# A change to a kernel

A Trainium2 kernel in Tile for eight cores. Each change is traced through the code before it is run; then its result is given, and at the end why.

## The inputs

From the reference program:

~~~python
D_MODEL = 1024
BATCH = 1
SEQ = 512
DEPTH = 2
N_HEADS = 8
Q_LORA = 256
KV_LORA = 128
QK_NOPE = 64
QK_ROPE = 32
QK_DIM = QK_NOPE + QK_ROPE
V_DIM = 64
ATTN_WIDTH = N_HEADS * V_DIM
ROPE_THETA = 10000.0
Q_BLOCK = 128
D_SSM = 512
GROUP_CH = 16
N_GROUPS = D_SSM // GROUP_CH
STATE = 64
DT_MIN = 0.001
DT_MAX = 0.1
D_FF = ((8 * D_MODEL + 3 * 256 - 1) // (3 * 256)) * 256
IN_COLS = Q_LORA + KV_LORA + QK_ROPE + D_SSM + 2 * D_MODEL
EPS = 1e-6
kernel_name = "mla_s5_gated_hybrid_encoder"
~~~

The reference program's inputs, by name, type and shape, before any split over the cores:

~~~text
x: bfloat16 [1, 512, 1024]
norm1_g: bfloat16 [2, 1024]
w_in: bfloat16 [2, 1024, 2976]
q_lat_g: bfloat16 [2, 256]
w_uq: bfloat16 [2, 256, 768]
kv_lat_g: bfloat16 [2, 128]
w_uk: bfloat16 [2, 128, 512]
w_uv: bfloat16 [2, 128, 512]
q_norm_g: bfloat16 [2, 96]
k_norm_g: bfloat16 [2, 96]
w_attn_up: bfloat16 [2, 512, 1024]
ssm_lam_re: bfloat16 [2, 2, 32, 64]
ssm_lam_im: bfloat16 [2, 2, 32, 64]
ssm_log_dt: bfloat16 [2, 2, 32]
ssm_b_re: bfloat16 [2, 2, 32, 64, 16]
ssm_b_im: bfloat16 [2, 2, 32, 64, 16]
ssm_c_re: bfloat16 [2, 2, 32, 16, 64]
ssm_c_im: bfloat16 [2, 2, 32, 16, 64]
ssm_d: bfloat16 [2, 512]
w_glu: bfloat16 [2, 512, 2048]
w_o: bfloat16 [2, 1024, 1024]
norm2_g: bfloat16 [2, 1024]
w_ffn_gate: bfloat16 [2, 1024, 2816]
w_ffn_up: bfloat16 [2, 1024, 2816]
w_ffn_down: bfloat16 [2, 2816, 1024]
~~~

## The kernel

This version passes the check below. Parts that the changes do not touch are left out, as marked.

~~~python
import math
from contextlib import ExitStack
import ml_dtypes
import numpy as np
import concourse.bass as bass
from concourse import mybir
ALU = mybir.AluOpType
AF = mybir.ActivationFunctionType
AX = mybir.AxisListType
BF = mybir.dt.bfloat16
F32 = mybir.dt.float32
FH = mybir.dt.float16
# ... lines 13 to 15 left out
NL = 2
SEQ = 512
FF = 352
FT = (128, 128, 96)
# ... lines 20 to 67 left out
def kernel(tc, ins, outs):
    nc = tc.nc
    V, S, T, D = nc.vector, nc.scalar, nc.tensor, nc.sync
# ... lines 71 to 82 left out
    P = InOrder()
# ... lines 84 to 89 left out
    with ExitStack() as es:
# ... lines 91 to 93 left out
        wk = es.enter_context(tc.sbuf_pool(name="wk", bufs=1))
        ps = es.enter_context(tc.psum_pool(name="ps", bufs=3))
        def mm(nm):
            return ps.tile([128, 512], F32, name=nm, tag="mm", bufs=3)
        def sm(nm, shape=(128, 512), dt=F32):
            return ps.tile(list(shape), dt, name=nm, tag="sm", bufs=3)
        def bb(nm, shape=(128, 512), dt=F32):
            return ps.tile(list(shape), dt, name=nm, tag="bb", bufs=2)
# ... lines 102 to 115 left out
        xb = cp.tile([128, 512], BF, name="xb")
# ... lines 117 to 119 left out
        S.dma_start(out=cf[:], in_=cf_d[:])
        lamin = cp.tile([16, 2, 2, 64], BF, name="lamin")
        for z, nm in enumerate(("ssm_lam_re", "ssm_lam_im")):
            S.dma_start(out=lamin[:, z], in_=ins[nm][:, :, :, :].rearrange("l d g p -> (l d g) p").unsqueeze(1).to_broadcast([16, 2, 64]))
        ldt = cp.tile([128, 16], BF, name="ldt")
        P.dma_start(out=ldt[:], in_=ins["ssm_log_dt"][:, :, :].rearrange("l d g -> (l d g)").partition_broadcast(128))
        bst = wp.tile([16, 3, 1024], BF, name="bst", tag="wfd")
        for z, nm in enumerate(("ssm_b_re", "ssm_b_im", "ssm_b_re")):
            P.dma_start(out=bst[:, z], in_=ins[nm][:, :, :, :, :].rearrange("l d g p c -> (l d g) (p c)"))
        idt = cp.tile([128, 128], BF, name="idt")
        D.dma_start(out=idt[:], in_=id_d[:])
# ... lines 131 to 146 left out
        wlat, wug, wuq, wuk, wuv, wau, wgl, wo, wfu, wfd = ({} for _ in range(10))
# ... lines 148 to 168 left out
            t = wgl[l] = wp.tile([128, 4, 256], BF, name=f"wgl{l}", tag="wgl")
# ... lines 170 to 172 left out
            t = wau[l] = wp.tile([128, 4, 128], BF, name=f"wau{l}", tag="wau")
# ... lines 174 to 178 left out
        def load_f(l):
            t = wfu[l] = wp.tile([128, 8, 2, FF], BF, name=f"wfu{l}", tag="wfu")
            r = []
            for h in range(2):
                for z, nm in enumerate(("w_ffn_gate", "w_ffn_up")):
                    wsrc = ins[nm][l].rearrange("(k p) c -> p k c", p=128)
                    for ch in range(2):
                        k0 = ch * 4 + h * 2
                        r.append(D.dma_start(out=t[:, k0:k0 + 2, z, :], in_=wsrc[:, k0:k0 + 2]))
            t = wfd[l] = wp.tile([128, 3, 1024], BF, name=f"wfd{l}", tag="wfd")
            r.append(D.dma_start(out=t[:, 0:2, :], in_=ins["w_ffn_down"][l][0:256, :].rearrange("(k p) c -> p k c", p=128)))
            r.append(D.dma_start(out=t[0:96, 2, :], in_=ins["w_ffn_down"][l][256:352, :]))
            return r
        def load_gx():
            for ch in range(2):
                D.dma_start(out=gx[ch * 64:ch * 64 + 64, :], in_=ins["norm1_g"][0:1, ch * 512:ch * 512 + 512].partition_broadcast(64))
        def load_g2():
            for n, nm in enumerate(("norm1_g", "norm2_g")):
                D.dma_start(out=g2[:, n], in_=ins[nm][:, :].rearrange("l (c f) -> c l f", c=2))
        def behind(dmas, mm_):
            for d in dmas:
                tc.add_manual_dep(d.ins, mm_.ins.name,
# ... lines 201 to 206 stand in the diff
        load_qkv(0)
        cin = cp.tile([64, 4, 3, 64], BF, name="cin")
# ... lines 209 to 215 stand in the diff
        D.dma_start(out=din[:], in_=ins["ssm_d"][:, :].rearrange("l (g c) -> (l g) c", c=16).unsqueeze(1).to_broadcast([8, 8, 16]))
        load_u(0)
        D.dma_start(out=cb[:], in_=cb_d[:])
        xr = xb
        identh = cp.tile([128, 128], FH, name="identh")
        cg = cp.tile([128, NL, 2, 32], F32, name="cg")
        sgt = cp.tile([128, NL, 2, 32], F32, name="sgt")
        def rope_tables(l):
            for z in range(2):
                P.tensor_tensor(cg[:, l, z, :], ropet[:, 0:32], qkg[:, l, z, 64:96], op=ALU.mult)
                P.tensor_tensor(sgt[:, l, z, 0:16], ropet[:, 32:48], qkg[:, l, z, 80:96], op=ALU.mult)
                P.tensor_tensor(sgt[:, l, z, 16:32], ropet[:, 48:64], qkg[:, l, z, 64:80], op=ALU.mult)
        st = {}
# ... lines 229 to 232 left out
        are = cp.tile([128, 16], F32, name="are")
        tht = cp.tile([128, 16], F32, name="tht")
        dcol = cp.tile([128, 8], F32, name="dcol")
        fl = "p a b -> p (a b)"
        sh9 = [128, 8, 9, 16]
# ... lines 238 to 281 left out
        def tab_rnd(l, E):
            turn, rnd = st["turn"], st["rnd"]
            E.tensor_scalar(rnd[:], turn[:], MAGIC, MAGIC, op0=ALU.add, op1=ALU.subtract)
            E.tensor_tensor(turn[:], turn[:], rnd[:], op=ALU.subtract)
        def tab_sin(l):
            turn, rnd = st["turn"], st["rnd"]
            sinR = st["sinR"] = cp.tile([128, 8, 64], FH, name=f"sinR{l}", tag="sinR")
            S.activation(rnd[:], turn[:], AF.Sin, scale=math.pi)
            S.activation(sinR[:], turn[:], AF.Sin, scale=s2pi)
            S.activation(rnd[:], rnd[:], AF.Square)
        def tab_cos(l):
# ... lines 293 to 295 left out
            pr = st["pr"] = cp.tile([128, 8, 9], F32, name=f"pr{l}", tag="pr")
            pi = st["pi"] = cp.tile([128, 8, 9], F32, name=f"pi{l}", tag="pi")
            V.tensor_tensor(pr[:], mag[:], cos9[:], op=ALU.mult)
            V.tensor_tensor(pi[:], mag[:], st["sin9"][:], op=ALU.mult)
        def tab_rot(l):
            cosR = st["cosR"] = cp.tile([128, 8, 64], FH, name=f"cosR{l}", tag="cosR")
            if l == 0:
                S.activation(cosR[:], st["rnd"][:], AF.Copy, scale=-2.0, bias=1.0)
            else:
                P.tensor_scalar(cosR[:], st["rnd"][:], -2.0, 1.0, op0=ALU.mult, op1=ALU.add)
# ... lines 306 to 313 left out
        def tab_b(l, E, mid=None):
            pr, pi, den = st["pr"], st["pi"], st["den"]
# ... lines 316 to 337 left out
        def tab_bb(l):
            cre, cim, cres, cims = st["coef"]
            bx, by = st["bx"][:, :, l * 8:l * 8 + 8], st["by"][:, :, l * 8:l * 8 + 8]
            s16 = [128, 16, 8]
            bb1 = st["bb1"] = cp.tile(s16, F32, name=f"bb1{l}", tag="bb1")
            bb2 = st["bb2"] = cp.tile(s16, F32, name=f"bb2{l}", tag="bb2")
            tb = cp.tile(s16, F32, name=f"tb{l}", tag="tb")
            def b3(t):
                return t[:].unsqueeze(1).to_broadcast(s16)
            V.tensor_tensor(bb1[:], bx, b3(cre), op=ALU.mult)
            V.tensor_tensor(tb[:], by, b3(cims), op=ALU.mult)
            V.tensor_tensor(bb2[:], by, b3(cres), op=ALU.mult)
            V.tensor_tensor(bb1[:], bb1[:], tb[:], op=ALU.add)
            V.tensor_tensor(tb[:], bx, b3(cim), op=ALU.mult)
            V.tensor_tensor(bb2[:], bb2[:], tb[:], op=ALU.subtract)
            V.tensor_copy(bpad[:, :, 112:128], bb1[:].rearrange("p c a -> p a c"))
        def tab_in(z):
            if z == 0:
# ... lines 356 to 361 stand in the diff
            bxy = cp.tile([128, 2, 16, 16], BF, name="bxy")
            S.copy(bxy[:].rearrange("p z c a -> p (z c a)"), pb[:].rearrange("p z c a -> p (z c a)"))
            st["bx"], st["by"] = bxy[:, 0], bxy[:, 1]
        def tab_c0():
            pc = st["pc"] = bb("pc", (128, 2, 4, 64), BF)
            for ld in range(4):
                for z in range(2):
                    T.transpose(pc[:, z, ld, :], cin[:, ld, z:z + 2, :].rearrange(fl), ident[0:64, 0:64])
        def tab_c1(nms):
            pc = st["pc"]
            for nm, z, sc in (("c1", 0, sgn2), ("c2", 1, -1.0), ("c1s", 0, -1.0), ("c2s", 1, sgn)):
                if nm in nms:
                    t = st[nm] = cp.tile([128, 16, 16], BF, name=nm)
                    S.activation(t[:].rearrange(fl), pc[:, z].rearrange(fl), AF.Copy, scale=sc)
        def tab_d():
            pcd = bb("pcd", (128, 8), BF)
            T.transpose(pcd[:], din[:].rearrange(fl), ident[0:8, 0:8])
            S.copy(dcol[:], pcd[:])
            tab_dg(0)
# ... lines 381 to 388 left out
        def tab_wb(l, z, E, ds=range(2)):
            if z == 0 and ds[0] == 0:
                st["wb"] = cp.tile([128, 8, 8, 16], FH, name=f"wb{l}", tag="wb")
            if ds[0] == 0:
                st[f"wt{z}"] = cp.tile([128, 8, 8, 16], FH, name=f"wt{z}_{l}", tag=f"wt{z}")
            t = st[f"wt{z}"]
            pw_, bb_ = ((st["pr"], st["bb1"]), (st["pi"], st["bb2"]))[z]
            for d in ds:
                ks = slice(7, None, -1) if d == 0 else slice(8, 0, -1)
                E.tensor_tensor(t[:, d * 4:d * 4 + 4], pw_[:, d * 4:d * 4 + 4, ks].unsqueeze(3).to_broadcast(s4),
                                bb_[:, :, d * 4:d * 4 + 4].rearrange("p c a -> p a c").unsqueeze(2).to_broadcast(s4), op=ALU.mult)
        def tab_wsum(l, E):
            E.tensor_tensor(st["wb"][:], st["wt0"][:], st["wt1"][:], op=ALU.add)
        def tab_s1(l):
            wb = st["wb"]
            s1 = S1[l] = cp.tile([128, 8, 192], FH, name=f"s1_{l}", tag="s1_")
            pS = bb(f"pS{l}", (128, 8, 128), FH)
            for dg in range(8):
                T.transpose(pS[:, dg, :], wb[:, dg].rearrange(fl), identh[:])
# ... lines 408 to 412 left out
            S.copy(S1[l][:, :, 128:192], st["pS"][:, :, 0:64])
        GSP = {"a": ("c1", "c2", ALU.add, GA), "b": ("c2s", "c1s")}
        def tab_gm(l, nm, z, E):
# ... lines 416 to 423 stand in the diff
            E.tensor_tensor(t[:], st[f"g{nm}0"][:], st[f"g{nm}1"][:], op=op)
        def tab_t(l, gs):
            ga = GA[l]
            if gs[0] == 0:
                st["pT"] = bb(f"pT{l}")
            pT = st["pT"]
            for g in gs:
                o = g * 128
                for ti in range(8):
                    bpf = bpad[:, g, (7 - ti) * 16:(7 - ti) * 16 + 128]
                    bpb = bpad[:, 4 + g, (7 - ti) * 16:(7 - ti) * 16 + 128]
                    T.matmul(pT[:, o + ti * 16:o + 128], lhsT=bpf, rhs=ga[:, g, 0:8 - ti, :].rearrange(fl), start=(ti == 0), stop=False)
                    if ti == 0:
                        T.matmul(pT[:, o:o + 128], lhsT=ident, rhs=dgc[:, l * 4 + g, :], start=False, stop=False)
                    T.matmul(pT[:, o:o + (ti + 1) * 16], lhsT=bpb, rhs=ga[:, 4 + g, 8 - ti:9, :].rearrange(fl), start=False, stop=(ti == 7))
        def tab_tg(l):
            tg = TG[l] = cp.tile([128, 4, 128], FH, name=f"tg{l}", tag="tg")
            S.copy(tg[:].rearrange(fl), st["pT"][:])
        def split(src, nm, tag, shape, eng=None):
            hi = wk.tile(shape, FH, name=f"{nm}hi", tag=f"{tag}hi")
            lo = wk.tile(shape, FH, name=f"{nm}lo", tag=f"{tag}lo")
            if eng is None:
                S.copy(hi[:], src)
            else:
                eng.tensor_copy(hi[:], src)
            V.tensor_tensor(lo[:], src, hi[:], op=ALU.subtract)
            return hi, lo
# ... lines 451 to 458 left out
        def spare(pt_, n):
            for _ in range(n):
                T.matmul(pt_[:, 256:512], lhsT=xb[:, 0:128], rhs=xb[:, 0:256], start=True, stop=True)
        def fill(w):
            w() if callable(w) else warm(w)
        def norm(xr, n, l, nm, prec, w=(0, 0)):
            scr = wk.tile([128, 512], BF, name=f"scr{nm}", tag="tz")
# ... lines 466 to 483 left out
            def tr(z, src, h):
                hs = slice(h * 256, h * 256 + 256)
                ov = owns[z][:].rearrange("p k r -> p (k r)")
                pt = sm(f"pt{nm}{z}{h}", (128, 256), FH)
# ... lines 488 to 498 left out
            def low():
                xl = wk.tile([128, 512], FH, name=f"xl{nm}", tag="xl")
# ... lines 501 to 512 left out
        class Deferred:
            def __init__(self, n, l, nm, rs, s_prev, base):
                self.n, self.l, self.nm = n, l, nm
                self.s = wk.tile([128, 1], F32, name=f"s{nm}", tag="dsc", bufs=2)
                if s_prev is None:
                    P.tensor_scalar_min(self.s[:], rs[:], 1.0)
                else:
                    P.tensor_scalar(self.s[:], rs[:], s_prev[:], 1.0, op0=ALU.mult, op1=ALU.min)
                self.es = wk.tile([128, 1], F32, name=f"es{nm}", tag="des", bufs=2)
                P.tensor_scalar(self.es[:], self.s[:], self.s[:], EPS, op0=ALU.mult, op1=ALU.mult)
                self.hs = wk.tile([128, 1], F32, name=f"hs{nm}", tag="dhs", bufs=2)
                P.tensor_scalar_mul(self.hs[:], self.s[:], 0.5)
                self.bs = base
            def base(self):
                self.x = wk.tile([128, 512], F32, name=f"xs{self.nm}", tag="xsc")
                S.activation(self.x[:], self.bs[:], AF.Copy, scale=self.s[:])
            def add(self, p0, p1, cs, src):
                V.scalar_tensor_tensor(self.x[p0:p1, cs], src, self.hs[p0:p1], self.x[p0:p1, cs], op0=ALU.mult, op1=ALU.add)
            def alloc(self):
                nm = self.nm
                self.own = wk.tile([128, 8, 64], FH, name=f"own{nm}", tag="own0")
# ... lines 534 to 540 stand in the diff
                V.tensor_tensor(self.own[:, ks], pt[:], gT[:, self.n, self.l, ks].unsqueeze(2).to_broadcast([128, 4, 64]), op=ALU.mult)
            def send(self):
                ov = self.own[:].rearrange("p k r -> p (k r)")
# ... lines 544 to 549 left out
            def square(self, h):
                if h == 0:
                    self.ss = wk.tile([128, 2], F32, name=f"ss{self.nm}", tag="ss2")
                scr = wk.tile([128, 256], BF, name=f"scr{self.nm}{h}", tag="tz")
                S.activation(scr[:], self.x[:, h * 256:h * 256 + 256], AF.Square, accum_out=self.ss[:, h:h + 1])
            def rms(self):
                nm = self.nm
                pss = sm(f"pss{nm}")
                for h in range(2):
                    m_ = T.matmul(pss[:, 0:1], lhsT=pair, rhs=self.ss[:, h:h + 1], start=(h == 0), stop=(h == 1))
# ... lines 560 to 590 left out
        for l in range(NL):
            prec = l == 0
            if l == 0:
# ... lines 594 to 600 stand in the diff
                for i, (kx, kw) in enumerate(ks):
                    st_, sp_ = first and i == 0, last and i == len(ks) - 1
                    T.matmul(pl[0:64, 0:256], lhsT=own[:, kx, :], rhs=wlat[l][:, kw, 0:256], start=st_, stop=sp_)
                    m_ = T.matmul(pl[64:128, 0:160], lhsT=own[:, kx, :], rhs=wlat[l][:, kw, 256:416], start=st_, stop=sp_)
                return m_
            if l == 0:
                warm(4)
# ... lines 608 to 634 stand in the diff
                return m_
            tgate, pgts = {}, {}
            def gate(z, i0=0, i1=8):
                if i0 == 0:
                    pgts[z] = (mm, sm)[z](f"pgt{l}{z}")
                for i, (kx, kw) in list(enumerate(KORD))[i0:i1]:
                    m_ = T.matmul(pgts[z][:], lhsT=wug[l][:, kw, 64 + z * 128:192 + z * 128], rhs=xk(allx, kx), start=(i == 0), stop=(i == 7))
                return m_
            def gate_t(z):
                t_ = tgate[z] = wk.tile([128, 512], FH, name=f"tg{l}{z}", tag=f"tgate{z}")
                if l == 0:
                    S.activation(t_[:], pgts[z][:], AF.Tanh, scale=0.5)
                else:
                    gs = wk.tile([128, 512], F32, name=f"gs{z}", tag="zs")
                    V.tensor_tensor(gs[:], pgts[z][:], nd.cf, op=ALU.mult)
                    S.activation(t_[:], gs[:], AF.Tanh, scale=0.5)
            def gate_u(z):
                t_ = tgate[z]
                V.tensor_scalar(t_[:], t_[:], 1.0, (1.0, 0.25)[z], op0=ALU.add, op1=ALU.mult)
            lscr = wk.tile([128, 256], BF, name=f"lscr{l}", tag="lscr")
            lss = wk.tile([128, 2], F32, name=f"lss{l}", tag="lss")
            krp = wk.tile([128, 32], F32, name=f"krp{l}", tag="krp")
            krs = wk.tile([128, 1], F32, name=f"krs{l}", tag="krs")
            lms = wk.tile([128, 2], F32, name=f"lms{l}", tag="lms")
            le = wk.tile([128, 2], F32, name=f"le{l}", tag="le")
            lrs = wk.tile([128, 2], F32, name=f"lrs{l}", tag="lrs")
            if l:
# ... lines 662 to 671 stand in the diff
            for rows, cols, n in ((slice(0, 64), slice(0, 256), 256), (slice(64, 128), slice(0, 128), 128)):
                if l == 0:
# ... lines 674 to 679 stand in the diff
                else:
# ... lines 681 to 694 stand in the diff
                plt2 = ps.tile([128, 64], FH, name=f"plu{l}{z}", tag="mm", bufs=3)
                for k in range(2):
                    T.transpose(plt[:, k], lp[0:64, k * 128:k * 128 + 128], identh[0:64, 0:64])
# ... lines 698 to 701 left out
                latTs.append(latT)
            if l == 0:
                P.tensor_scalar_mul(krp[:], krr[:], lrs[:, 0:1])
            else:
# ... lines 706 to 724 stand in the diff
            pv = sm(f"pv{l}")
            for hh in range(2):
                for z, latT in enumerate(latTs):
# ... lines 728 to 736 left out
            qst = wk.tile([128, 8], F32, name=f"qst{l}", tag="qst")
            qrs = wk.tile([128, 8], F32, name=f"qrs{l}", tag="qrs")
            qscr = wk.tile([128, 640], F32, name=f"qscr{l}", tag="zs")
# ... lines 740 to 750 stand in the diff
                tab_s1c(l)
# ... lines 752 to 758 stand in the diff
            V.reduce_sum(qst[:, 4:8], qscr[:, 384:640].rearrange("p (h d) -> p h d", h=4), axis=AX.X)
# ... lines 760 to 782 stand in the diff
                    for tau in range(8):
                        T.matmul(pug[:, g * 64:g * 64 + 64], lhsT=eg[0:64, g, (7 - tau) * 16:(7 - tau) * 16 + 128],
                                 rhs=ut[:].rearrange("p (n t) -> p t n", t=8)[:, tau, :], start=(tau == 0), stop=(tau == 7))
                return pug
            qd = F32 if prec else FH
            k1 = wk.tile([128, 4, 64], F32, name=f"k1{l}", tag="k1")
            V.tensor_tensor(k1[:], pk[:, 0:256].rearrange("p (h d) -> p h d", h=4),
                            qkg[:, l, 1, 0:64].unsqueeze(1).to_broadcast([128, 4, 64]), op=ALU.mult)
# ... lines 791 to 793 left out
            V.tensor_tensor(q1[:, :, 0:64], pqv[:, :, 0:64], qkg[:, l, 0, 0:64].unsqueeze(1).to_broadcast([128, 4, 64]), op=ALU.mult)
            kqf = {"k": wk.tile([128, 4, 96], qd, name=f"kf{l}", tag="kf"), "q": wk.tile([128, 4, 96], qd, name=f"qf{l}", tag="qf")}
            kf, qf = kqf["k"], kqf["q"]
            V.tensor_tensor(kf[:, :, 0:64], k1[:], qrs[:, 4:8].unsqueeze(2).to_broadcast([128, 4, 64]), op=ALU.mult)
            V.tensor_tensor(kf[:, :, 64:96], kr1[:].unsqueeze(1).to_broadcast([128, 4, 32]),
                            qrs[:, 4:8].unsqueeze(2).to_broadcast([128, 4, 32]), op=ALU.mult)
            kqp = {}
            def kq_split(nm):
                kqp[nm] = split(kqf[nm][:], f"{nm}f{l}", f"{nm}s", [128, 4, 96]) if prec else [kqf[nm]]
            def kq_send(nm):
                parts = kqp[nm]
                np_ = len(parts)
                ksend = wk.tile([96, 2, 4, np_, 64], FH, name=f"{nm}snd{l}", tag=f"{nm}snd")
                for y, qp in enumerate(parts):
                    pqk = sm(f"p{nm}{l}{y}", (128, 4, 2, 64), FH)
                    for j in range(4):
                        T.transpose(pqk[0:96, j].rearrange(fl), qp[:, j, :], identh[:])
# ... lines 811 to 813 left out
                    else:
                        kqp[nm + "c"] = S.copy(dst, pqk[0:96])
                kt = wk.tile([96, np_, 8, 64], FH, name=f"{nm}t{l}", tag=f"{nm}t")
                bcast(kt[:], ksend[:].rearrange("p h j z f -> p (h j) z f"), "R p S z f -> S p z R f", True, f"{nm}t")
                return kt
            pug = ssm_shuffle()
# ... lines 820 to 833 stand in the diff
            V.tensor_tensor(qtmp[:, :, 16:32], pqv[:, :, 64:80], sgt[:, l, 0, 16:32].unsqueeze(1).to_broadcast([128, 4, 16]), op=ALU.mult)
            V.tensor_tensor(q1[:, :, 64:96], q1[:, :, 64:96], qtmp[:], op=ALU.add)
# ... lines 836 to 845 stand in the diff
                    for l2 in range(NL):
# ... lines 847 to 854 stand in the diff
            for dg in range(8):
                o = slice(dg * 64, dg * 64 + 64)
                ur = ug[:, dg % 4, :] if dg < 4 else ug[:, dg % 4, ::-1]
                T.matmul(pz1[:, o], lhsT=S1[l][:, dg, 0:128], rhs=ur, start=True, stop=True)
                mpz = T.matmul(pz2[:, o], lhsT=S1[l][:, dg, 64:192], rhs=ur, start=True, stop=True)
            if l:
                qT = kq_send("q")
                mpz = gate(0, 4, 8)
            t_f = load_f(l)
            behind((t_o[2:] if l == 0 else t_br) + t_f[:8], mpz)
            cR = st["cosR"][:].rearrange(fl)
            sR = st["sinR"][:].rearrange(fl)
# ... lines 867 to 871 left out
            pSs, pes, oas, oTs = {}, {}, [], []
            def att_s(t):
                pS_ = pSs[t] = mm(f"pS_{l}{t}")
                terms = [(0, 0)] if not prec else [(0, 0), (0, 1), (1, 0)]
                for ti, (qa, ka) in enumerate(terms):
                    m_ = T.matmul(pS_[:], lhsT=qT[:, qa, 2 * t:2 * t + 2, :].rearrange(fl),
# ... lines 878 to 881 left out
            def att_x(t):
                nmx = wk.tile([128, 1], F32, name=f"nmx{l}{t}", tag="nmx", bufs=4)
                V.tensor_reduce(nmx[:], pSs[t][:], axis=AX.X, op=ALU.max, negate=True)
                pe = wk.tile([128, 512], FH, name=f"pe{l}{t}", tag="pe", bufs=3)
                sme = wk.tile([128, 1], F32, name=f"sme{l}{t}", tag="sme", bufs=4)
                S.activation(pe[:], pSs[t][:], AF.Exp, bias=nmx[:], accum_out=sme[:])
                pes[t] = [pe, sme]
            def att_n(t):
                rse = wk.tile([128, 1], F32, name=f"rse{l}{t}", tag="rse", bufs=4)
                V.reciprocal(rse[:], pes[t][1][:])
                dgs = wk.tile([128, 128], FH, name=f"dgs{l}{t}", tag="dgs", bufs=2)
                V.tensor_scalar_mul(dgs[:], ident, rse[:])
                pes[t].append(dgs)
            def att_p(t):
                pe, _, dgs = pes[t]
                pp = sm(f"pp{l}{t}")
                for kq in range(4):
                    T.matmul(pp[:, kq * 128:kq * 128 + 128], lhsT=pe[:, kq * 128:kq * 128 + 128],
                             rhs=dgs[:], start=True, stop=True)
                pes[t].append(pp)
            def att_c(t):
                pT_ = wk.tile([128, 512], FH, name=f"pT_{l}{t}", tag="pT_", bufs=2)
                S.copy(pT_[:], pes[t][3][:])
                pes[t].append(pT_)
            def att_o(t):
                po = sm(f"po{l}{t}")
                for kq in range(4):
                    T.matmul(po[0:64, 0:128], lhsT=vt[:, kq, :], rhs=pes[t][4][:, kq * 128:kq * 128 + 128],
                             start=(kq == 0), stop=(kq == 3))
                if t % 2 == 0:
                    oTs.append(wk.tile([64, 256], FH, name=f"oT{l}{t // 2}", tag="oT", bufs=2))
                oT = oTs[-1]
                V.tensor_copy(oT[:, (t % 2) * 128:(t % 2) * 128 + 128], po[0:64, 0:128])
                if t % 2:
                    oa = wk.tile([128, 4, 256], FH, name=f"oa{l}{t // 2}", tag=f"oa{t // 2}")
                    bcast(oa[:].rearrange("p j f -> p (j f)"), oT[:], "R (i j) f -> S (R i) (j f)", False, f"o{t // 2}",
                          own=oa[:], j=4, i=16)
                    oas.append(oa)
            gate(1)
# ... lines 921 to 924 left out
            V.tensor_tensor(za[:], za[:], zb[:], op=ALU.add)
            V.tensor_tensor_scan(zs[:], st["dec"][:].rearrange(fl), za[:], 0.0, op0=ALU.mult, op1=ALU.add)
            V.tensor_tensor(zc[:].rearrange(fl), zs[:], cR, op=ALU.mult)
            V.tensor_tensor(zn[:].rearrange(fl), zs[:], sR, op=ALU.mult)
            att_s(0)
            if l == 0:
                tab_t(0, range(4))
                tab_tg(0)
# ... lines 933 to 940 stand in the diff
                o = g * 64
                T.matmul(py[:, o:o + 64], lhsT=TG[l][:, g, :], rhs=ug[:, g, :], start=True, stop=False)
                for ti, (tab, zz) in enumerate(((ga, zc), (GB[(l, "b", 0)], zn), (GB[(l, "b", 1)], zn))):
                    T.matmul(py[:, o + 1:o + 64], lhsT=tab[:, g, 1:9, :].rearrange(fl), rhs=zz[:, g, 0:63], start=False, stop=False)
                    T.matmul(py[:, o:o + 63], lhsT=tab[:, 4 + g, 0:8, :].rearrange(fl), rhs=zz[:, 4 + g, 62::-1],
# ... lines 946 to 948 left out
            S.activation(y2[:], py[:, 0:256], AF.Square)
            att_x(1)
            V.tensor_scalar(y2[:], y2[:], 0.044715, 1.0, op0=ALU.mult, op1=ALU.add)
            V.tensor_tensor(y2[:], y2[:], py[:, 0:256], op=ALU.mult)
            att_n(0)
# ... lines 954 to 1021 stand in the diff
            if l + 1 < NL:
                rope_tables(l + 1)
# ... lines 1024 to 1026 left out
            pw = sm(f"pw{l}")
            for k in range(8):
                for ch in range(2):
                    mpw = T.matmul(pw[ch * 64:ch * 64 + 64, :], lhsT=mA[:, k, :], rhs=wo[l][:, k, ch * 512:ch * 512 + 512],
                             start=(k == 0), stop=(k == 7))
                    if k == 0 and ch == 0 and l + 1 < NL:
                        behind(load_lat(l + 1, 0) + load_lat(l + 1, 1), mpw)
            x2 = sp.tile([128, 512], F32, name=f"x2{l}", tag="x2")
            nf.alloc()
            for h in range(2):
                hs = slice(h * 256, h * 256 + 256)
                nf.add(0, 128, hs, pw[:, hs])
# ... lines 1039 to 1067 left out
            def up(pt_, f, z, i0, i1):
                for i, (kx, kw) in list(enumerate(KORD))[i0:i1]:
                    m_ = T.matmul(pt_[0:FT[f], :], lhsT=wfu[l][:, kw, z, f * 128:f * 128 + FT[f]], rhs=xk(allx2, kx),
                                  start=(i == 0), stop=(i == 7))
                return m_
            for f in range(2):
                for z in range(2):
                    m_ = up(pgu[f][z], f, z, 0, 4)
# ... lines 1076 to 1109 left out
            if l + 1 < NL:
                behind(load_qkv(l + 1) + load_u(l + 1) + load_gates(l + 1) + load_o(l + 1), mark0)
                tab_rot(l + 1)
                tab_dec(l + 1)
                tab_gm(l + 1, "a", 0, P)
                tab_gm(l + 1, "a", 1, P)
            f_t(1)
            f_h(1)
            pgu[2].append(mm(f"pgu{l}21"))
            up(pgu[2][1], 2, 1, 0, 8)
            f_g(2)
            if l + 1 < NL:
                tab_wb(l + 1, 0, V, (0,))
# ... lines 1123 to 1129 stand in the diff
            else:
                xr = sp.tile([128, 512], F32, name=f"xr{l + 1}", tag="xr")
            das = {}
            def down(p):
                n, c0 = p // 2, p * 256
                dp = wk.tile([128, 4, 256], FH, name=f"dp{l}{p}", tag="dp", bufs=3)
                pds = [(mm if q < 2 else bb)(f"pd{l}{p}{q}") for q in range(4)]
# ... lines 1137 to 1144 left out
                for q in range(4):
# ... lines 1146 to 1148 left out
                    else:
                        S.activation(dp[:, q], pds[q][:, 0:256], AF.Copy, scale=nf.col[:, q:q + 1])
                da = das[p] = wk.tile([128, 4, 256], FH, name=f"da{l}{p}", tag="da", bufs=3)
                bcast(da[:].rearrange(fl), dp[:].rearrange(fl), "R (S i) f -> S (R i) f", True, f"d{p}", own=da[:], i=16)
# ... lines 1153 to 1158 stand in the diff
                    nd.add(n * 64, n * 64 + 64, cs, dsum[hn, cs])
                else:
                    V.scalar_tensor_tensor(xo[hn, cs], dsum[hn, cs], 0.5, x2[hn, cs], op0=ALU.mult, op1=ALU.add)
            def fin(p):
                    n, c0 = p // 2, (p % 2) * 256
                    hn, cs = slice(n * 64, n * 64 + 64), slice(c0, c0 + 256)
# ... lines 1165 to 1167 left out
                    (D if p % 2 == 0 else S).dma_start(out=ov[p], in_=xa)
# ... lines 1169 to 1171 left out
            if not last:
                tab_wb(l + 1, 0, V, (1,))
# ... lines 1174 to 1179 left out
            dsm(0)
            down(3)
            if last:
                fin(0)
                dsm(1)
                fin(1)
                dsm(2)
                fin(2)
                dsm(3)
                fin(3)
            else:
                dsm(1)
# ... lines 1192 to 1200 stand in the diff
~~~

## The check

Each version is built for the chip and then run in the instruction-level simulator with its race detector on. The run must end, and the outputs must be finite and agree with the reference within bounds. A version can fail by a data race, a semaphore race, a deadlock, NaN or inf, wrong values, a read of memory that it has not written, or a refusal by the build. The simulator fills memory that was never written with NaN and refuses most reads of bytes that still belong to an earlier tile. Tile gives a tile its slot at its first write; tiles of one tag take their slots in the order in which the code first writes them, while other ready work may be reordered; a deadlock over slots is found when the kernel is built. The race detector takes semaphore waits and drains, with what follows from them, as order. Queue order serves between TensorE's matmuls and transposes, except in the row-tile case below; on another engine it does not order a compute instruction's write after an earlier compute instruction's read, whatever the distance. It also counts as data races, when nothing orders them, two engines on one PSUM bank and 32-partition quadrant, reads included; two matmuls from different row tiles of one tiling mode into one bank and quadrant; and two Pool instructions in which different Q7 cores both read or both write the same 16 partitions, the cores being counted from each operand's start partition. A wait on an engine's compute instruction covers its earlier compute instructions. Most reads of SBUF or PSUM bytes last written under another tensor's name are refused, padding included.

## Change 1, to the kernel above

~~~diff
--- before.py
+++ after.py
@@ -201,6 +201,7 @@
                                   mybir.DependencyInfo(mybir.DependencyClass.Sync, mybir.DependencyReason.DATA))
         load_gx()
         load_lat(0, 0)
+        pid = D.partition_id()
         load_lat(0, 1)
         D.dma_start(out=glat[0:64], in_=ins["q_lat_g"][:, :].partition_broadcast(64))
         D.dma_start(out=glat[64:128, :, 0:128], in_=ins["kv_lat_g"][:, :].partition_broadcast(64))
@@ -209,7 +210,6 @@
         din = cp.tile([8, 8, 16], BF, name="din")
         for z, nm in ((0, "ssm_c_re"), (1, "ssm_c_im"), (2, "ssm_c_re")):
             D.dma_start(out=cin[:, :, z, :], in_=ins[nm][:, :, :, :, :].rearrange("l d g c p -> (g c) (l d) p"))
-        pid = D.partition_id()
         D.dma_start(out=ropet[:], in_=rope_d[bass.ds(pid * 128, 128), :])
         D.dma_start(out=qkg[:, :, 0, :], in_=ins["q_norm_g"][:, :].partition_broadcast(128))
         D.dma_start(out=qkg[:, :, 1, :], in_=ins["k_norm_g"][:, :].partition_broadcast(128))
@@ -356,6 +356,8 @@
                 st["pb"] = bb("pb", (128, 2, 16, 16), BF)
             pb = st["pb"]
             if z < 2:
+                if z == 1:
+                    pass
                 for c in range(16):
                     T.transpose(pb[:, z, c, :], bst[:, z:z + 2, :].rearrange("a z f -> a (z f)")[:, c::16], ident[0:16, 0:16])
                 return
@@ -416,8 +418,12 @@
             t = st[f"g{nm}{z}"] = cp.tile(sh9, FH, name=f"gt{z}{nm}_{l}", tag=f"gt{z}{nm}")
             c = st[GSP[nm][z]]
             GB[(l, nm, z)] = t
-            return E.tensor_tensor(t[:], (st["pr"], st["pi"])[z][:].unsqueeze(3).to_broadcast(sh9),
-                            c[:, l * 8:l * 8 + 8].unsqueeze(2).to_broadcast(sh9), op=ALU.mult)
+            r = []
+            for ds in (slice(0, 4), slice(4, 8)) if E is P else (slice(0, 8),):
+                sh = [128, ds.stop - ds.start, 9, 16]
+                r.append(E.tensor_tensor(t[:, ds], (st["pr"], st["pi"])[z][:, ds].unsqueeze(3).to_broadcast(sh),
+                                         c[:, l * 8 + ds.start:l * 8 + ds.stop].unsqueeze(2).to_broadcast(sh), op=ALU.mult))
+            return r
         def tab_ga(l, nm, E):
             _, _, op, dst = GSP[nm]
             t = dst[l] = cp.tile(sh9, FH, name=f"g{nm}{l}", tag=f"g{nm}")
@@ -534,7 +540,7 @@
                 self.allx = [wk.tile([128, 8, 256], FH, name=f"allx{nm}{h}", tag=f"allx{h}") for h in range(2)]
             def half(self, h):
                 ks = slice(h * 4, h * 4 + 4)
-                pt = sm(f"pt{self.nm}{h}", (128, 4, 64))
+                pt = ps.tile([128, 4, 64], F32, name=f"pt{self.nm}{h}", tag="mm", bufs=3)
                 for b in range(2):
                     T.transpose(pt[:, b * 2:b * 2 + 2].rearrange("p a b -> p (a b)"),
                                 self.x[:, h * 256 + b * 128:h * 256 + b * 128 + 128], identf[:])
@@ -594,7 +600,7 @@
                 owns, allx, low, rs1 = norm(xr, 0, l, f"a{l}", prec, (3, pre0))
             else:
                 owns, allx = [nd.own], nd.allx
-            pl = sm(f"pl{l}")
+            pl = (mm if l else sm)(f"pl{l}")
             no = len(owns)
             def lat_mm(z, ks, first, last):
                 own = owns[z]
@@ -608,27 +614,25 @@
                 tr_low = low()
                 KL = sorted(KORD, key=lambda t: t[1])
                 lat_mm(0, KL, True, False)
-                tab_in(0)
                 tr_low()
-                tab_in(1)
                 tab_den(0)
                 tab_cos(0)
                 tab_dec(0)
                 nf = Deferred(1, 0, "f0", rs1, None, xr)
                 nf.base()
                 mlat = lat_mm(1, KL, False, True)
-                tab_c0()
-                tab_in(2)
-                tab_c1(("c1", "c2"))
+                tab_in(0)
                 load_g2()
                 load_gates(0)
             else:
                 nd.rms()
-                V.scalar_tensor_tensor(xr[:], dsum[:], 0.5, x2[:], op0=ALU.mult, op1=ALU.add)
                 mlat = lat_mm(0, KORD, True, True)
                 nd.factor()
+                for h in range(2):
+                    hs = slice(h * 256, h * 256 + 256)
+                    V.scalar_tensor_tensor(xr[:, hs], dsums[h][:, hs], 0.5, x2[:, hs], op0=ALU.mult, op1=ALU.add)
             t_br = load_br(l)
-            pu = None
+            pu = (mm if l else bb)(f"pu{l}")
             def u_mm(i0, i1):
                 for i, (kx, kw) in list(enumerate(KORD))[i0:i1]:
                     m_ = T.matmul(pu[0:64, :], lhsT=wug[l][:, kw, 0:64], rhs=xk(allx, kx), start=(i == 0), stop=(i == 7))
@@ -662,10 +666,6 @@
                 rsx = wk.tile([128, 1], F32, name="rsx", tag="rsx")
                 P.tensor_tensor(rsx[:], nd.rs[:], nd.rs[:], op=ALU.mult)
             krr = wk.tile([128, 32], F32, name=f"krr{l}", tag="krr")
-            for rows in (slice(64, 128), slice(0, 64)):
-                S.activation(lscr[rows, 0:128], pl[64:128, 0:128], AF.Square, scale=128 ** -0.5, accum_out=lss[rows, 1:2])
-            for rows in (slice(64, 128), slice(0, 64)):
-                S.activation(lscr[rows], pl[0:64, 0:256], AF.Square, scale=1.0 / 16, accum_out=lss[rows, 0:1])
             lat32 = wk.tile([128, 256], F32 if prec else FH, name=f"lat32{l}", tag="y2" if prec else "lath")
             if prec:
                 V.memset(lat32[64:128, 128:256], 0.0)
@@ -674,6 +674,13 @@
                     V.tensor_tensor(lat32[rows, 0:n], pl[rows, cols], glat[rows, l, 0:n], op=ALU.mult)
                 else:
                     V.scalar_tensor_tensor(lat32[rows, 0:n], pl[rows, cols], nd.rs[rows], glat[rows, l, 0:n], op0=ALU.mult, op1=ALU.mult)
+            for rows in (slice(0, 64), slice(64, 128)):
+                V.tensor_copy(krr[rows], pl[64:128, 128:160])
+            lparts = split(lat32[:], f"lat{l}", "lat", [128, 256], V) if prec else [lat32]
+            S.activation(lscr[64:128, 0:128], pl[64:128, 0:128], AF.Square, scale=128 ** -0.5, accum_out=lss[64:128, 1:2])
+            S.activation(lscr[0:64], pl[0:64, 0:256], AF.Square, scale=1.0 / 16, accum_out=lss[0:64, 0:1])
+            V.tensor_copy(lss[0:64, 1:2], lss[64:128, 1:2])
+            V.tensor_copy(lss[64:128, 0:1], lss[0:64, 0:1])
             def lat_rs():
                 if l == 0:
                     P.tensor_scalar_add(lms[:], lss[:], EPS)
@@ -681,14 +688,10 @@
                     P.tensor_scalar(lms[:], lss[:], rsx[:], EPS, op0=ALU.mult, op1=ALU.add)
                 P.tensor_tensor(lrs[:], lms[:, 1:2].to_broadcast([128, 2]), ph[:], op=ALU.pow)
                 P.tensor_tensor(le[:], lms[:], e96[:], op=ALU.mult)
-            if l == 0:
-                tab_b(0, P, lat_rs)
-            else:
-                lat_rs()
+            lat_rs()
+            if l:
                 nd.factor_send()
-            for rows in (slice(0, 64), slice(64, 128)):
-                V.tensor_copy(krr[rows], pl[64:128, 128:160])
-            lparts = split(lat32[:], f"lat{l}", "lat", [128, 256], V) if prec else [lat32]
+                u_mm(0, 4)
             latTs = []
             for z, lp in enumerate(lparts):
                 plt = sm(f"plt{l}{z}", (128, 2, 64), FH)
@@ -706,19 +709,7 @@
                 P.tensor_scalar(krp[:], krr[:], nd.rs[:], lrs[:, 0:1], op0=ALU.mult, op1=ALU.mult)
             S.activation(lscr[:, 0:32], krp[:], AF.Square, accum_out=krs[:])
             if l == 0:
-                tab_c1(("c2s", "c1s"))
-                tab_rnd(0, V)
-                tab_d()
-                rope_tables(0)
-                tab_sin(0)
-                tab_rot(0)
-            pu = (mm if l else bb)(f"pu{l}")
-            kr1 = wk.tile([128, 32], F32, name=f"kr1{l}", tag="kr1")
-            ktmp = wk.tile([128, 32], F32, name=f"ktmp{l}", tag="ktmp")
-            P.tensor_tensor(kr1[:], krp[:], cg[:, l, 1, :], op=ALU.mult)
-            P.tensor_tensor(ktmp[:, 0:16], krp[:, 16:32], sgt[:, l, 1, 0:16], op=ALU.mult)
-            P.tensor_tensor(ktmp[:, 16:32], krp[:, 0:16], sgt[:, l, 1, 16:32], op=ALU.mult)
-            P.tensor_tensor(kr1[:], kr1[:], ktmp[:], op=ALU.add)
+                tab_b(0, V)
             no = len(latTs)
             pk = sm(f"pk{l}")
             pq = sm(f"pq{l}")
@@ -740,11 +731,12 @@
             S.activation(qscr[:, 384:640], pk[:, 0:256], AF.Square)
             S.activation(qscr[:, 0:384], pq[:, 0:384], AF.Square)
             if l:
-                u_mm(0, 4)
+                u_mm(4, 8)
                 tab_s1(1)
-                tab_t(1, (2, 3))
-                u_mm(4, 8)
                 gate(0, 0, 4)
+            else:
+                tab_c0()
+                tab_in(1)
             vs = wk.tile([64, 512], FH, name=f"vs{l}", tag="vs")
             S.activation(vs[:], pv[0:64, :], AF.Copy, scale=lrs[0:64, 1:2])
             if l:
@@ -752,7 +744,6 @@
                 tab_tg(l)
                 nf = Deferred(1, l, f"f{l}", nd.rs, nd.s, xr)
                 nf.base()
-                tab_gm(1, "b", 0, P)
             vt = wk.tile([128, 4, 64], FH, name=f"vt{l}", tag="vt")
             bcast(vt[:].rearrange("p q f -> p (q f)"), vs[:], "R (q i) (S f) -> S (R i) (q f)", True, "v",
                   own=vt[:], q=4, i=16, f=64)
@@ -760,23 +751,34 @@
             V.tensor_scalar(qst[:, 4:8], qst[:, 4:8], krs[:], 1.0 / 96, op0=ALU.add, op1=ALU.mult)
             V.tensor_scalar_add(qst[:, 4:8], qst[:, 4:8], le[:, 1:2])
             P.tensor_tensor(qrs[:, 4:8], qst[:, 4:8], mhalf[:, 4:8], op=ALU.pow)
-            if l == 0:
-                tab_bb(0)
-                tab_wb(0, 1, P)
             V.reduce_sum(qst[:, 0:4], qscr[:, 0:384].rearrange("p (h d) -> p h d", h=4), axis=AX.X)
             V.tensor_scalar_add(qst[:, 0:4], qst[:, 0:4], le[:, 0:1])
             P.tensor_tensor(qrs[:, 0:4], qst[:, 0:4], mhalf[:, 0:4], op=ALU.pow)
             if l == 0:
-                tab_gm(0, "b", 0, P)
+                rope_tables(0)
+            kr1 = wk.tile([128, 32], F32, name=f"kr1{l}", tag="kr1")
+            ktmp = wk.tile([128, 32], F32, name=f"ktmp{l}", tag="ktmp")
+            P.tensor_tensor(kr1[:], krp[:], cg[:, l, 1, :], op=ALU.mult)
+            P.tensor_tensor(ktmp[:, 0:16], krp[:, 16:32], sgt[:, l, 1, 0:16], op=ALU.mult)
+            P.tensor_tensor(ktmp[:, 16:32], krp[:, 0:16], sgt[:, l, 1, 16:32], op=ALU.mult)
+            P.tensor_tensor(kr1[:], kr1[:], ktmp[:], op=ALU.add)
+            ut = wk.tile([64, 512], FH, name=f"ut{l}", tag="ut")
+            if l == 0:
+                tab_in(2)
                 t_o = load_o(0)
                 behind(t_o[:2], u_mm(0, 8))
-            ut = wk.tile([64, 512], FH, name=f"ut{l}", tag="ut")
-            if l == 0:
+                tab_c1(("c1", "c2"))
                 S.copy(ut[:], pu[0:64, :])
+                tab_c1(("c2s", "c1s"))
+                gate(0, 0, 4)
+                tab_rnd(0, V)
+                tab_bb(0)
+                tab_wb(0, 1, V, (0,))
+                tab_wb(0, 1, P, (1,))
+                tab_gm(0, "a", 0, P)
             else:
                 V.tensor_tensor(ut[:], pu[0:64, :], nd.cf[0:64], op=ALU.mult)
-            if l == 0:
-                gate(0, 0, 4)
+                tab_gm(1, "b", 0, P)
             def ssm_shuffle():
                 pug = bb(f"pug{l}")
                 for g in range(4):
@@ -820,14 +822,14 @@
             ug = wk.tile([128, 4, 64], FH, name=f"ug{l}", tag="ug")
             if l:
                 S.copy(ug[:].rearrange(fl), pug[:, 0:256])
+            else:
+                tab_wb(0, 0, V)
             kq_split("k")
-            if l == 0:
-                tab_wb(0, 0, V)
             kT = kq_send("k")
             if l:
-                behind([tab_gm(1, "b", 1, P)], kqp["kc"])
-            if l == 0:
-                behind([tab_gm(0, "b", 1, P)], kqp["kc"])
+                behind(tab_gm(1, "b", 1, P), kqp["kc"])
+            else:
+                tab_gm(0, "a", 1, P)
                 S.copy(ug[:].rearrange(fl), pug[:, 0:256])
             V.tensor_tensor(q1[:, :, 64:96], pqv[:, :, 64:96], cg[:, l, 0, :].unsqueeze(1).to_broadcast([128, 4, 32]), op=ALU.mult)
             V.tensor_tensor(qtmp[:, :, 0:16], pqv[:, :, 80:96], sgt[:, l, 0, 0:16].unsqueeze(1).to_broadcast([128, 4, 16]), op=ALU.mult)
@@ -836,10 +838,13 @@
             V.tensor_tensor(qf[:], q1[:], qrs[:, 0:4].unsqueeze(2).to_broadcast([128, 4, 96]), op=ALU.mult)
             kq_split("q")
             if l == 0:
+                gate(0, 4, 8)
+                qT = kq_send("q")
                 tab_wsum(0, V)
-                tab_gm(0, "a", 0, V)
                 tab_s1(0)
-                gate(0, 4, 8)
+                behind(tab_gm(0, "b", 0, P), kqp["qc"])
+                tab_gm(0, "b", 1, P)
+                tab_d()
                 V.tensor_copy(identf[:], ident)
                 pg2 = sm("pg2", (128, 2, NL, 4, 2))
                 for n in range(2):
@@ -847,8 +852,8 @@
                         for b in range(4):
                             T.matmul(pg2[:, n, l2, b], lhsT=g2[:, n, l2, b * 128:b * 128 + 128], rhs=ident[0:2, 0:2], start=True, stop=True)
                 V.tensor_copy(gT[:].rearrange("p n l k -> p (n l k)"), pg2[:].rearrange("p n l b c -> p (n l b c)"))
-                qT = kq_send("q")
-                tab_gm(0, "a", 1, V)
+                tab_sin(0)
+                tab_rot(0)
                 tab_ga(0, "a", V)
             pz1 = bb(f"pz1{l}")
             pz2 = bb(f"pz2{l}")
@@ -933,8 +938,6 @@
             att_s(1)
             py = bb(f"py{l}")
             pyt = bb(f"pyt{l}")
-            if l:
-                spare(pyt, 8)
             att_x(0)
             ga = GA[l]
             for g in range(4):
@@ -954,68 +957,64 @@
             att_s(3)
             att_p(0)
             S.activation(y2[:], y2[:], AF.Tanh, scale=math.sqrt(2 / math.pi))
-            att_x(2)
             yg = wk.tile([128, 4, 64], FH, name=f"yg{l}", tag="yg")
             V.scalar_tensor_tensor(yg[:].rearrange(fl), y2[:], 1.0, py[:, 0:256], op0=ALU.add, op1=ALU.mult)
+            att_x(2)
             att_n(1)
             att_c(0)
-            spare(pyt, 4)
-            att_p(1)
+            spare(pyt, 3)
             pyv = pyt[0:64, :].rearrange("p (n t) -> p t n", t=8)
             for tau in range(8):
                 for g in range(4):
                     T.matmul(pyv[:, tau, :], lhsT=ft[:, tau, (3 - g) * 16:(3 - g) * 16 + 64], rhs=yg[:, g, :],
                              start=(g == 0), stop=(g == 3))
             att_x(3)
+            att_p(1)
             att_c(1)
             att_n(2)
-            att_o(0)
             att_p(2)
             yt = wk.tile([64, 512], FH, name=f"yt{l}", tag="yt")
             V.tensor_copy(yt[:], pyt[0:64, :])
             ya = wk.tile([128, 4, 512], FH, name=f"ya{l}", tag="ya")
             bcast(ya[:].rearrange("p j f -> p (j f)"), yt[:], "R (i j) f -> S (R i) (j f)", False, "y", own=ya[:], j=4, i=16)
+            att_o(0)
+            att_n(3)
+            att_o(1)
+            att_c(2)
+            att_p(3)
+            att_c(3)
+            pa = [mm(f"pa{l}{h}") for h in range(2)]
+            for _ in range(4):
+                T.matmul(pa[0][:], lhsT=xb[:, 0:128], rhs=xb[:], start=True, stop=True)
+            att_o(2)
+            att_o(3)
             if l:
                 gate_t(0)
-            att_o(1)
-            att_c(2)
-            att_n(3)
-            att_p(3)
-            att_c(3)
-            att_o(2)
-            att_o(3)
             gate_t(1)
             gate_u(0)
             gate_u(1)
-            pz = [bb(f"pzz{l}{z}") for z in range(2)]
-            pa = mm(f"pa{l}")
+            pz = [bb(f"pzz{l}0"), bb(f"pzz{l}1"), sm(f"pzz{l}2")]
             a1 = wk.tile([128, 512], FH, name=f"a1{l}", tag="a1")
             mT = wk.tile([128, 8, 64], FH, name=f"mT{l}", tag="mT")
             tz = wk.tile([128, 512], FH, name=f"tz{l}", tag="tz")
             b1 = wk.tile([128, 512], FH, name=f"b1{l}", tag="b1")
-            def br_a(h):
-                hs = slice(h * 256, h * 256 + 256)
+            c1 = wk.tile([128, 512], FH, name=f"c1_{l}", tag="xl")
+            HS = [slice(0, 256), slice(256, 512)]
+            for j in range(4):
+                T.matmul(pz[0][:], lhsT=wgl[l][:, j, 0:128], rhs=ya[:, j, :], start=(j == 0), stop=(j == 3))
+            V.tensor_tensor(c1[:], tgate[1][:], pz[0][:], op=ALU.mult)
+            for h in range(2):
                 for j in range(4):
-                    m_ = T.matmul(pa[:, hs], lhsT=wau[l][:, j, :], rhs=oas[h][:, j, :], start=(j == 0), stop=(j == 3))
-                V.tensor_tensor(a1[:, hs], tgate[0][:, hs], pa[:, hs], op=ALU.mult)
+                    T.matmul(pz[1 + h][:, HS[h]], lhsT=wgl[l][:, j, 128:256], rhs=ya[:, j, HS[h]], start=(j == 0), stop=(j == 3))
+                S.activation(tz[:, HS[h]], pz[1 + h][:, HS[h]], AF.Tanh, scale=0.25)
+                V.scalar_tensor_tensor(b1[:, HS[h]], tz[:, HS[h]], 1.0, c1[:, HS[h]], op0=ALU.add, op1=ALU.mult)
+            for h in range(2):
+                for j in range(4):
+                    m_ = T.matmul(pa[h][:, HS[h]], lhsT=wau[l][:, j, :], rhs=oas[h][:, j, :], start=(j == 0), stop=(j == 3))
                 if h == 0:
                     behind(t_f[8:], m_)
-            for _ in range(5):
-                T.matmul(pa[:], lhsT=xb[:, 0:128], rhs=xb[:], start=True, stop=True)
-            for j in range(4):
-                T.matmul(pz[0][:], lhsT=wgl[l][:, j, 0:128], rhs=ya[:, j, :], start=(j == 0), stop=(j == 3))
-            c1 = wk.tile([128, 512], FH, name=f"c1_{l}", tag="xl")
-            V.tensor_tensor(c1[:], tgate[1][:], pz[0][:], op=ALU.mult)
-            br_a(0)
-            for h in range(2):
-                hs = slice(h * 256, h * 256 + 256)
-                for j in range(4):
-                    T.matmul(pz[1][:, hs], lhsT=wgl[l][:, j, 128:256], rhs=ya[:, j, hs], start=(j == 0), stop=(j == 3))
-                S.activation(tz[:, hs], pz[1][:, hs], AF.Tanh, scale=0.25)
-                V.scalar_tensor_tensor(b1[:, hs], tz[:, hs], 1.0, c1[:, hs], op0=ALU.add, op1=ALU.mult)
-                if h:
-                    br_a(1)
-                V.tensor_tensor(mT[:, h * 4:h * 4 + 4].rearrange(fl), a1[:, hs], b1[:, hs], op=ALU.add)
+                V.tensor_tensor(a1[:, HS[h]], tgate[0][:, HS[h]], pa[h][:, HS[h]], op=ALU.mult)
+            V.tensor_tensor(mT[:].rearrange(fl), a1[:], b1[:], op=ALU.add)
             warm(W["wo"])
             mA = wk.tile([128, 8, 64], FH, name=f"mA{l}", tag="mA")
             bcast(mA[:], mT[:], "R p S f -> S p R f", True, "m")
@@ -1123,7 +1122,7 @@
             f_t(2)
             for h in range(2):
                 f_h(2, h * 2, h * 2 + 2)
-            dsum = sm(f"dsum{l}")
+            dsums = [sm(f"dsum{l}{h}") for h in range(2)]
             last = l + 1 == NL
             if last:
                 xo = wk.tile([128, 512], BF, name="xo", tag="xo")
@@ -1153,6 +1152,7 @@
             def dsm(p):
                 n, c0 = p // 2, (p % 2) * 256
                 hn, cs = slice(n * 64, n * 64 + 64), slice(c0, c0 + 256)
+                dsum = dsums[p % 2]
                 for q in range(4):
                     T.matmul(dsum[hn, cs], lhsT=sel[:, q, :], rhs=das[p][:, q], start=(q == 0), stop=(q == 3))
                 if not last:
@@ -1192,9 +1192,10 @@
                 tab_t(1, (0, 1))
                 dsm(2)
                 nd.alloc()
+                dsm(3)
                 nd.half(0)
                 nd.square(0)
-                dsm(3)
                 nd.half(1)
                 nd.send()
                 nd.square(1)
+                tab_t(1, (2, 3))
~~~

### Trace

1. The hunks, in order.
 - `pid` is read earlier on the sync engine.
 - `tab_in` gains a dead `pass`.
 - `tab_gm` splits its Pool write in two and returns a list.
 - `Deferred.half` moves `pt` from tag sm to mm; `pl` goes to mm in layer 1.
 - Layer 0 `tab_*` calls move; `xr` is formed after `nd.factor()`, from `dsums`; `pu` is named early.
 - `lss` is squared once per half and copied across by Vector; `lat_rs`, `tab_b`, `lparts`, `u_mm(0, 4)` move.
 - `rope_tables(0)` and `kr1` move later; `tab_bb`, `tab_wb`, `tab_gm`, `tab_rnd`, `tab_d`, `tab_sin`, `tab_rot` are re-placed; `kqp["qc"]` is used.
 - `spare` calls shrink; the attention tail is reordered; `pz` becomes two bb and one sm, `pa` two mm.
 - `dsum` becomes two sm tiles; `dsm(3)` and `tab_t(1, (2, 3))` move to the end of layer 0.

2. `pid`: its one printed user, `rope_d[bass.ds(pid * 128, 128), :]`, follows it. The `pass` does nothing.

3. `tab_gm`. For Pool, ds is 0:4 then 4:8, and `sh = [128, 4, 9, 16]`. `c[:, l * 8 + ds.start:l * 8 + ds.stop]` is 8:12 and 12:16 for l=1, inside the 16 columns of `c1` and its kin. All of `t` is written. Both instructions span 128 partitions from 0, so each Q7 core keeps its own rows. Callers that use the result pass it to `behind`, which iterates: `behind(tab_gm(1, "b", 1, P), kqp["kc"])` has lost its brackets. Consistent.

4. Is `kqp["qc"]` set? It is stored by `kqp[nm + "c"] = S.copy(dst, pqk[0:96])`, in an else whose condition is left out. The key is formed from `nm`, and `kq_send("q")` runs before `behind(tab_gm(0, "b", 0, P), kqp["qc"])`. The printed lines support it. Could the wait close a cycle through Pool order? That copy needs `qf`, hence `qrs` and `cg`, all issued on Pool earlier. No cycle.

5. Order of values in layer 0. `tab_in(0)` writes `pb` z=0, `tab_in(1)` z=1, and `tab_in(2)` copies it and sets `bx`, `by`; `tab_bb(0)` comes after. `tab_c1(("c1", "c2"))` and `(("c2s", "c1s"))` both precede `tab_gm(0, "a", 0, P)`. `tab_b(0, V)` precedes `tab_bb`, which unpacks `st["coef"]`; the body of `tab_b` is mostly left out. `tab_wb(0, 1, V, (0,))` allocates `wt1`, and the Pool call with `(1,)` fills d=1 of it. `tab_wb(0, 0, V)` allocates `wb` and `wt0` before `tab_wsum`. `tab_rnd` precedes `tab_sin`, then `tab_rot`, before `cR` is formed. `tab_d` precedes `tab_t(0, range(4))`, which reads `dgc`. `rope_tables(0)` precedes `kr1`. Each read has its writer ahead.

6. bb in layer 0, two slots. Of the printed ones, `pb` is written first, then `pc` by `tab_c0`. `pu` is named early but is first written in `u_mm(0, 8)`, after `tab_in(2)` has copied `pb` out, so it takes that slot. `pc` ends with the second `tab_c1`, `pu` with `S.copy(ut[:], pu[0:64, :])`. Then come `pug`, `pS0`, `pcd`, `pz1`, `pz2`. `pug` is drained by `S.copy(ug...)` before `tab_s1(0)`, and so leaves a slot for `pcd` even while `pS0` is read. `bst` shares tag wfd; its last read, `tab_in(1)`, is ahead of `load_f(0)`.

7. `lss`. Scalar writes `[64:128, 1:2]` and `[0:64, 0:1]`; Vector copies give `[0:64, 1:2]` and `[64:128, 0:1]`. That is four quarters, all written before `lat_rs`, with the same values as the removed pairs. Start partitions 0 and 64 are used on either side, with one SBUF input per copy, so the two-input quadrant hang that the Trainium skill gives under VectorE does not arise. `lparts` is split after both `lat32` halves and, in layer 0, the memset.

8. mm in layer 1, three slots. The two `pt` tiles of `half` end with the multiply into `own`. Then `pl1`, `pu1` at `u_mm(0, 4)`, `plu`, and `pgt0` at `gate(0, 0, 4)`. Can `pgt0` find a slot? Every read of `pl1` is ahead of it. `pgt0` then stays until `gate_t(0)`, leaving two: `pS_0` and `pS_1`, reused after `att_x(0)` and `att_x(1)`; `att_s(3)` stands after `att_x(1)`. `pa[0]` is first written after `att_x(2)` and `att_x(3)`, and `pa[1]` in the last loop, so `pgt0`, `pa0`, `pa1` make three.

9. sm in the attention tail, with `pgt1` held: two slots. pp0 takes A, pp1 takes B, and pp2 takes A after `att_c(0)`. po0 takes B after `att_c(1)`. po1 is written before `att_c(2)` frees A; is a slot free? po0 is drained by `V.tensor_copy(oT...)` inside `att_o(0)`, so B is. pp3 follows `att_c(2)`; po2 and po3 follow drained tiles. `pT_` has bufs=2: `att_c(2)` needs `att_o(0)` and `att_c(3)` needs `att_o(1)`, both ahead. `dgs`, bufs=2: `att_n(2)` follows `att_p(0)`, `att_n(3)` follows `att_p(1)`. `pe`, bufs=3: `att_x(3)` follows `att_p(0)`. All release in order.

10. Merge. `pz[1 + h][:, HS[h]]` and `pa[h][:, HS[h]]` are read in exactly the halves written. Fillers go to `pa[0]` before its group, whose j=0 has `start`; by the Trainium skill's PSUM page that clears the bits and overwrites. `pz[2]` in sm comes after `gate_t(1)` releases `pgt1`. `c1`, `a1` and `b1` are all full width before `mT` is formed. `yt` reads `pyt[0:64]`, which eight tau groups cover, so dropping `spare(pyt, 8)` leaves no hole.

11. `dsums`. For p=0..3, `dsums[p % 2]` gets partitions n*64 and columns (p%2)*256. `dsums[h][:, hs]` reads columns h*256 over 128 partitions: from p=0,2 for h=0 and p=1,3 for h=1. `half(0)` needs p=0,2 and `half(1)` needs p=1,3; all are done.

12. Does holding two `dsums` strand sm? They live until the `xr` operations after `nd.factor()`. `pss` is the third. `half` and `pl` no longer ask for sm, which is what leaves this slot. The rest of `rms` and `factor` is left out; if it held two sm tiles at once, the slots would lock, but nothing printed does. `plt` follows `xr`.

13. `tab_t(1, (2, 3))` at the end of layer 0 uses the `pT1` begun by `(0, 1)`, after the last `down`, and `tab_tg(1)` drains it. The second bb slot serves `pS1`, and `pug` follows both. Each g's `start` clears bits only over groups already closed.

14. `u_mm(0, 4)` ahead of the layer 1 transposes waits for `allx`, which `nd.send()` issued in layer 0, so no core waits on something it has yet to send.

15. Forecast: no fault follows from the printed lines. The riskiest new access is the pair of `dsums` tiles held into layer 1 against three sm slots; it is closed, as far as shown, by `pl = (mm if l else sm)` and the mm tag in `half`. The unprinted parts of `factor` and `kq_send` leave some doubt. A pass is expected.

Verdict before the run: it passes the check (chance of passing: 77 in 100).

### Result

The version passed the check.

## Why change 1 passed

A near version deadlocked:

~~~text
concourse.bass_interp.DeadlockException: Deadlock detected!
Tile pcra1_1610 (needed by I-1611, InstMatmult from kernel.py::576) is waiting for a slot of tag 'sm' of pool 'ps' (bufs=3); all of that tag's slots are held by dsum00_1358, dsum01_1359, pl1_1584.
If the tiles on a line above must be live at the same time, raise bufs= for their tag or give some of them another tag.
Core 0, ins I-1613, InstTensorCopy from kernel.py::578 deadlocked waiting for instruction I-1611, InstMatmult from kernel.py::576 to complete in instruction I-1613
[cut]
~~~

From that version to this one:

~~~diff
--- before.py
+++ after.py
@@ -541,5 +541,5 @@
             def half(self, h):
                 ks = slice(h * 4, h * 4 + 4)
-                pt = sm(f"pt{self.nm}{h}", (128, 4, 64))
+                pt = ps.tile([128, 4, 64], F32, name=f"pt{self.nm}{h}", tag="mm", bufs=3)
                 for b in range(2):
                     T.transpose(pt[:, b * 2:b * 2 + 2].rearrange("p a b -> p (a b)"),
@@ -601,5 +601,5 @@
             else:
                 owns, allx = [nd.own], nd.allx
-            pl = sm(f"pl{l}")
+            pl = (mm if l else sm)(f"pl{l}")
             no = len(owns)
             def lat_mm(z, ks, first, last):
~~~

The weak place is tag `sm` at the start of layer 1, with three slots. The change makes two accumulators, `dsums = [sm(f"dsum{l}{h}") for h in range(2)]`, and reads them last in `V.scalar_tensor_tensor(xr[:, hs], dsums[h][:, hs], ...)`, which is written after `nd.factor()`. So, since `tc.manual_schedule` in this kernel keeps Vector's instructions in written order, two of three slots stay held through `nd.rms()` and `nd.factor()`, and one remains for what that stretch writes.

The near version kept `pl = sm(f"pl{l}")`. Its message lists the holders as `dsum00_1358`, `dsum01_1359` and `pl1_1584`, with `pcra1_1610` waiting. The allocation of `pcra1` is in lines left out; placing it in `factor` is likely.

In this version `pl = (mm if l else sm)(f"pl{l}")` puts `pl1` under `mm`, so the third `sm` slot can pass to the tile that waited. `half` moves its `pt` to `mm` as well. The message does not list `pt`, so whether that second move was needed is not run.

The deciding rule, that a tile waits at its first write until one of its tag's `bufs` slots is released, comes from the check's text and the message. Tile found that deadlock while building, so no program reached a chip.

The trace in hindsight. The forecast was right. Step 12 decided it: it counted both `dsums` and named the lines moving `half` and `pl` off `sm`. It rested on left-out lines: "The rest of `rms` and `factor` is left out"; the near message supplies the unseen demand, `pcra1`, and the pass settles that doubt. Step 4 also leans on a left-out condition, and step 5 on the mostly unprinted `tab_b`.

Step 1 is false on `dsm(3)`: that call already stood at the end of layer 0, and the diff moves it earlier there, ahead of `nd.half(0)`; only `tab_t(1, (2, 3))` moves to the end.

Step 8 says more than the page shows in "Every read of `pl1` is ahead of it": the `krr` copies, the squares and the `lat32` reads are printed ahead, but other lines before `gate(0, 0, 4)` are left out, so the page does not show "every". The pass settles that the slots suffice. The remaining counts in steps 9 to 11 agree with the printed lines.

To carry over. When a change keeps two PSUM tiles of a three-slot tag live across a later stage, list every tile of that tag first written before their last read, including those in helper methods, and check that other long-lived tiles there use another tag.
